# A change to a kernel

A Trainium2 kernel in Tile for eight cores. Each change is traced through the code before it is run; then its result is given, and at the end why.

## The inputs

From the reference program:

~~~python
D_MODEL = 1024
BATCH = 1
SEQ = 512
DEPTH = 1
GRID_W = 64
HEAD_DIM = 64
NA_HEADS = 8
NA_WIN_H = 8
NA_WIN_W = 16
GQA_HEADS = 8
GQA_KV_HEADS = 2
Q_BLOCK = 128
ROPE_THETA = 10000.0
PEER_HEADS = 8
PEER_NKEYS = 128
PEER_EXPERTS = PEER_NKEYS * PEER_NKEYS
PEER_QDIM = 256
PEER_HALF = PEER_QDIM // 2
PEER_TOPK = 16
PEER_CHUNK = 128
EPS = 1e-6
NA_WIDTH = NA_HEADS * HEAD_DIM
GQA_Q_WIDTH = GQA_HEADS * HEAD_DIM
GQA_KV_WIDTH = GQA_KV_HEADS * HEAD_DIM
IN_SPLITS = (NA_WIDTH, NA_WIDTH, NA_WIDTH, GQA_Q_WIDTH, GQA_KV_WIDTH, GQA_KV_WIDTH, D_MODEL, D_MODEL)
IN_WIDTH = sum(IN_SPLITS)
IN_SPLIT_POINTS = tuple(int(p) for p in np.cumsum(IN_SPLITS)[:-1])
kernel_name = "hybrid_natten_gqa_peer_encoder"
_drawn_inputs = setup_float32
def setup_float32(seed: int = 0) -> dict:
    key = jax.random.key(0)
    ks = jax.random.split(key, 16)
    f32 = jnp.float32
    nrm = lambda k, shape, scale: jax.random.normal(k, shape, f32) * scale
    return {
        "x": nrm(ks[0], (BATCH, SEQ, D_MODEL), 1.0),
        "norm1_g": 1.0 + nrm(ks[1], (DEPTH, D_MODEL), 0.1),
        "w_in": nrm(ks[2], (DEPTH, D_MODEL, IN_WIDTH), D_MODEL ** -0.5),
        "na_rpb": nrm(ks[3], (DEPTH, NA_HEADS, 2 * NA_WIN_H - 1, 2 * NA_WIN_W - 1), 0.5),
        "gqa_q_norm_g": 1.0 + nrm(ks[4], (DEPTH, HEAD_DIM), 0.1),
        "gqa_k_norm_g": 1.0 + nrm(ks[5], (DEPTH, HEAD_DIM), 0.1),
        "w_proj_a": nrm(ks[6], (DEPTH, NA_WIDTH, D_MODEL), NA_WIDTH ** -0.5),
        "w_proj_b": nrm(ks[7], (DEPTH, GQA_Q_WIDTH, D_MODEL), GQA_Q_WIDTH ** -0.5),
        "w_out": nrm(ks[8], (DEPTH, D_MODEL, D_MODEL), D_MODEL ** -0.5),
        "norm2_g": 1.0 + nrm(ks[9], (DEPTH, D_MODEL), 0.1),
        "peer_w_q": nrm(ks[10], (DEPTH, D_MODEL, PEER_HEADS * PEER_QDIM), D_MODEL ** -0.5),
        "peer_sub_keys": nrm(ks[11], (DEPTH, PEER_HEADS, 2, PEER_NKEYS, PEER_HALF), PEER_HALF ** -0.5),
        "peer_u": nrm(ks[12], (DEPTH, PEER_EXPERTS, D_MODEL), D_MODEL ** -0.5),
        "peer_v": nrm(ks[13], (DEPTH, PEER_EXPERTS, D_MODEL), PEER_HEADS ** -0.5),
        "norm_f_g": 1.0 + nrm(ks[14], (D_MODEL,), 0.1),
    }
def setup_float32(seed=0):
    import zlib
    import numpy as np
    out = dict(_drawn_inputs(seed))
    spreads = {}
    factors = {'gqa_q_norm_g': 4.656, 'gqa_k_norm_g': 4.395}
    for name, (base, spread) in spreads.items():
        noise = np.random.default_rng([zlib.crc32(name.encode()), seed]).standard_normal(out[name].shape)
        drawn = base * np.exp(spread * noise) if base else spread * noise
        out[name] = jnp.asarray(drawn.astype(out[name].dtype))
    for name, factor in factors.items():
        out[name] = (out[name] * factor).astype(out[name].dtype)
    return out
def setup_inputs():
    return {k: jnp.asarray(v).astype(jnp.bfloat16) for k, v in setup_float32(0).items()}
~~~

## The kernel

This version passes the check below. Parts that the changes do not touch are left out, as marked.

~~~python
import numpy as np
import ml_dtypes
from concourse import mybir
import concourse.bass as bass
from concourse.kernels.custom_comms.mesh import tile_mesh_alltoall_device, tile_mesh_allgather_device
BF = mybir.dt.bfloat16
F32 = mybir.dt.float32
U32 = mybir.dt.uint32
I32 = mybir.dt.int32
SYNC = mybir.DependencyInfo(mybir.DependencyClass.Sync, mybir.DependencyReason.DATA)
ALL = [list(range(8))]
A8 = ("core_a", "core_b", "hbm")
ACT = mybir.ActivationFunctionType
OP = mybir.AluOpType
AX = mybir.AxisListType
NEG = -1e30
EPS = 1e-6
# ... lines 18 to 25 left out
def _tables():
# ... lines 27 to 40 left out
    cb = np.concatenate([np.eye(128, dtype=np.float32), np.ones((128, 128), np.float32), iota, msk], 1)
    return np.ascontiguousarray(rope, dtype=np.float32), cb.astype(bf)
def kernel(tc, ins, outs):
    nc = tc.nc
    V, S, T, P = nc.vector, nc.scalar, nc.tensor, nc.gpsimd
    rope_np, cb_np = _tables()
    rope_d = nc.inline_tensor(rope_np, name="ropetab")
    cb_d = nc.inline_tensor(cb_np, name="cbtab")
    pid = nc.sync.partition_id()
    kvo = (pid // 4) * 64
    with (
# ... lines 52 to 57 stand in the diff
        cur = {"k": 0, "a": 0, "w": 0, "q": 0, "u": 0}
        K0 = 16384
        base = {"k": 0, "t": K0, "u": K0 + 32768, "q": K0 + 65536, "w": K0 + 98304, "a": K0 + 131072}
        def mk(name, shape, dt, reg, at=None):
            n = int(np.prod(shape[1:])) * esz[dt]
            n = (n + 31) // 32 * 32
            if at is None:
                at = cur[reg]
                cur[reg] += n
            MX[reg] = max(MX.get(reg, (0, '')), (at + n, name))
            return sb.tile(shape, dt, name=name, tag=name, offset=base[reg] + at)
        def tp(name):
            return ps.tile([128, 1024], BF, name=name, tag="tp", bufs=2)
        def mm(name):
            return ps.tile([128, 512], F32, name=name, tag="mm", bufs=6)
        def bcast(ap, shape):
            return ap.to_broadcast(shape)
        cb = mk("cb", [128, 448], BF, "k")
        ident, ones, iota, wmask = cb[:, 0:128], cb[:, 128:256], cb[:, 256:384], cb[:, 384:448]
        identf = mk("identf", [128, 128], F32, "k")
        onesf = mk("onesf", [128, 128], F32, "k")
        gro = mk("gro", [24, 128], BF, "k")
        gcol = mk("gcol", [128, 24], F32, "k")
        g1f, g2f, gff = gcol[:, 0:8], gcol[:, 8:16], gcol[:, 16:24]
        iou = mk("iou", [128, 128], U32, "k")
        code = mk("code", [128, 80], U32, "k")
        keys = mk("keys", [128, 2, 128], BF, "k")
# ... lines 85 to 90 stand in the diff
        whi = mk("whi", [128, 8, 640], BF, "a")
        wlo = mk("wlo", [128, 8, 128], BF, "a")
        ropet = mk("ropet", [128, 2, 4, 64], F32, "a")
        gqk = mk("gqk", [128, 2, 64], BF, "a")
        ropeC = mk("ropeC", [128, 4, 2, 64], F32, "a")
# ... lines 96 to 211 stand in the diff
            gsw = gqk[:, j, :].rearrange("p (s h i) -> p s h i", s=2, h=2)
            for h in range(2):
                for s in range(2):
                    P.tensor_tensor(
# ... lines 216 to 313 stand in the diff
        V.tensor_copy(xownT[:].rearrange("p n t -> p (n t)"), t[:, 0:512])
        t = tp("kt")
# ... lines 316 to 375 stand in the diff
        a_c = cur["a"]
        cur["a"] = 24576
        rtt = {}
        for ch in range(2):
            rtt[ch] = dict(
                sc=rt(f"sc{ch}", [128, 4, 128], U32), tmp=rt(f"tmp{ch}", [128, 4, 128], F32),
# ... lines 382 to 385 left out
        for ch in range(2):
            cur["a"] = (40960, a_c)[ch]
            rtt[ch].update(
                v16=rt(f"v16{ch}", [128, 4, 16], F32), i16=rt(f"i16{ch}", [128, 4, 16], U32), if16=rt(f"if16{ch}", [128, 4, 16], BF),
                bs=rt(f"bs{ch}", [128, 2, 16], F32), ab=rt(f"ab{ch}", [128, 2, 2, 16], U32),
                abf=rt(f"abf{ch}", [128, 4, 16], BF), oh=rt(f"oh{ch}", [128, 64, 16], BF), pr=rt(f"pr{ch}", [128, 64, 16], BF),
                ij=rt(f"ij{ch}", [128, 4, 16], BF), gg=rt(f"gg{ch}", [128, 2, 16], BF), dif=rt(f"dif{ch}", [128, 2, 16], F32),
                th=rt(f"th{ch}", [128, 2, 16], F32), dn=rt(f"dn{ch}", [128, 2, 16], F32), z=rt(f"z{ch}", [128, 2], F32),
# ... lines 394 to 406 stand in the diff
            v = d["v16"]
            for g in range(4):
                V.max(v[:, g, 0:8], scf[:, g, :])
                V.match_replace(d["tmp"][:, g, :], v[:, g, 0:8], scf[:, g, :], -3e38)
                V.max(v[:, g, 8:16], d["tmp"][:, g, :])
            V.tensor_scalar(d["i16"][:], v[:].bitcast(U32), 127, None, OP.bitwise_and)
# ... lines 413 to 434 left out
            V.tensor_tensor(d["pr"][:].rearrange("p (g k) a -> p g k a", g=4), d["oh"][:].rearrange("p (g k) a -> p g k a", g=4),
                            d["if16"][:].unsqueeze(2).to_broadcast([128, 4, 16, 16]), OP.mult)
            with nc.allow_low_precision("exact integers below 128"):
                V.tensor_reduce(d["ij"][:].rearrange("p g k -> p (g k)"), d["pr"][:], AX.X, OP.add)
            V.tensor_scalar(d["dn"][:], d["th"][:], -1.0, 1.0, OP.mult, OP.add)
            V.reciprocal(d["dn"][:], d["dn"][:])
            V.scalar_tensor_tensor(d["th"][:], d["th"][:], 1.0, d["dn"][:], OP.add, OP.mult)
# ... lines 442 to 447 stand in the diff
                    src = d["gg"][:, m, :] if q == 2 else d["ij"][:, m * 2 + q, :]
                    T.transpose(t[0:16, (q * 2 + m) * 128:(q * 2 + m + 1) * 128], src, ident)
            V.tensor_copy(d["snd"][:], t[0:16, 0:768].rearrange("p (q s t) -> p s q t", q=3, s=8))
# ... lines 451 to 469 stand in the diff
                pz = mm(f"pact{i}")
# ... lines 471 to 485 stand in the diff
        fin = []
        for c in range(2):
            fin.append(dict(
                x2=mk(f"x2{c}", [128, 8, 32], F32, "a", at=1024 + c * 4096), sq=mk(f"fsq{c}", [128, 8, 32], BF, "a", at=2048 + c * 4096),
                rs=mk(f"frs{c}", [128, 32], F32, "a", at=2560 + c * 4096), ys=mk(f"ys{c}", [128, 256], BF, "a", at=2688 + c * 4096),
                x2g=mk(f"x2g{c}", [128, 8, 32], F32, "a", at=3200 + c * 4096), rv=mk(f"frv{c}", [128, 32], F32, "a", at=4224 + c * 4096),
# ... lines 492 to 504 stand in the diff
                    n = n2 * 2 + nn
                    for i in range(16):
                        T.matmul(po[:, nn * 256:(nn + 1) * 256], lhsT=vt[i // 4][:, i % 4, n * 128:(n + 1) * 128], rhs=h[:, i, :], start=(i == 0), stop=(i == 15))
                (V.tensor_copy if n2 % 2 == 0 else S.copy)(
                    osend[ch][:, :, n2 * 2:n2 * 2 + 2, :], po[:].rearrange("p (n s t) -> p s n t", n=2, s=8))
            tile_mesh_alltoall_device(tc, orv[ch][:], osend[ch][:].rearrange("p s n t -> p s (n t)"), replica_groups=ALL)
        def finish(ch):
# ... lines 512 to 514 left out
            for r in range(8):
                T.matmul(pr[:, 0:256], lhsT=ident, rhs=orv[ch][:, r, :], start=(r == 0), stop=(r == 7))
            V.tensor_tensor(f["x2"][:], pr[:, 0:256].rearrange("p (n t) -> p n t", n=8), x1T[:, :, ts], OP.add)
            S.activation(f["sq"][:], f["x2"][:], ACT.Square)
            V.tensor_tensor(f["x2g"][:], f["x2"][:], gff.unsqueeze(2).to_broadcast([128, 8, 32]), OP.mult)
            p2 = mm(f"pf{ch}")
# ... lines 521 to 527 stand in the diff
                q, nn = n // 2, n % 2
                T.transpose(t[q * 32:(q + 1) * 32, nn * 128:(nn + 1) * 128], yl[ch][:, n, :], ident, tile_position=(0, q * 32))
            V.tensor_copy(f["ys"][:], t[:, 0:256])
            tile_mesh_allgather_device(tc, yr[ch][:], f["ys"][:], "R P F -> S P R F", replica_groups=ALL)
# ... lines 532 to 538 stand in the diff
~~~

## The check

Each version is built for the chip and then run in the instruction-level simulator with its race detector on. The run must end, and the outputs must be finite and agree with the reference within bounds. A version can fail by a data race, a semaphore race, a deadlock, NaN or inf, wrong values, a read of memory that it has not written, or a refusal by the build. The simulator fills memory that was never written with NaN and refuses most reads of bytes that still belong to an earlier tile. Tile gives a tile its slot at its first write; tiles of one tag take their slots in the order in which the code first writes them, while other ready work may be reordered; a deadlock over slots is found when the kernel is built.

## Change 1, to the kernel above

~~~diff
--- before.py
+++ after.py
@@ -52,6 +52,7 @@
         tc.sbuf_pool(name="sb", bufs=1) as sb,
         tc.psum_pool(name="ps", bufs=1) as ps,
         tc.tile_pool(name="dr", bufs=1, space=bass.MemoryType.DRAM) as dr,
+        tc.manual_schedule(),
     ):
         esz = {BF: 2, F32: 4, U32: 4, I32: 4}
         MX = {}
@@ -85,6 +86,7 @@
         KT = mk("KT", [128, 2, 128], BF, "k")
         x1T = mk("x1T", [128, 8, 64], F32, "k")
         xownT = mk("xownT", [128, 8, 64], BF, "k")
+        xown = mk("xown", [64, 1024], BF, "k")
         x = mk("x", [128, 4, 1024], BF, "a")
         xT = mk("xT", [128, 8, 512], BF, "a")
         wr = mk("wr", [128, 8, 640], BF, "a")
@@ -96,116 +98,112 @@
         ropeS = mk("ropeS", [128, 4, 2, 64], F32, "a")
         T2 = mk("T2", [128, 14, 64], BF, "a")
         zrow = mk("zrow", [128, 128], BF, "a")
+        wab = mk("wab", [128, 8, 1024], BF, "w")
+        wout = mk("wout", [128, 8, 1024], BF, "w")
+        un = [mk(f"un{i}", [128, 4, 1024], BF, "u") for i in range(4)]
+        uT = sb.tile([128, 8, 2048], BF, name="uT", tag="uT", offset=base["t"])
+        wq = mk("wq", [128, 8, 256], BF, "q")
+        dum = mk("dum", [128, 8], F32, "k")
+        zd = dr.tile([15, 8192], BF, name="zd")
         xin = ins["x"][0].rearrange("(a p) d -> p a d", p=128)
         w_in = ins["w_in"][0].rearrange("(n p) c -> p n c", p=128)
-        for a in range(2):
-            nc.sync.dma_start(out=x[:, 2 * a:2 * a + 2, :], in_=xin[:, 2 * a:2 * a + 2, :])
-        nc.scalar.dma_start(out=cb[:], in_=cb_d[:, :])
+        u_in = ins["peer_u"][0].rearrange("(i p) d -> p i d", p=128)
+        v_in = ins["peer_v"][0].rearrange("(i p) d -> p i d", p=128)
+        D = nc.sync.dma_start
+        def wload(lo, n, off):
+            D(out=wr[:, :, lo:lo + n], in_=w_in[:, :, bass.ds(off, n)])
+        D(out=x[:, 0, :], in_=xin[:, 0, :])
+        D(out=cb[:], in_=cb_d[:, :])
+        for a in range(1, 4):
+            D(out=x[:, a, :], in_=xin[:, a, :])
         for j, g in enumerate((ins["norm1_g"][0], ins["norm2_g"][0], ins["norm_f_g"])):
-            nc.scalar.dma_start(out=gro[j * 8:j * 8 + 8, :], in_=g.rearrange("(n p) -> n p", p=128))
+            D(out=gro[j * 8:j * 8 + 8, :], in_=g.rearrange("(n p) -> n p", p=128))
         P.memset(zrow[0:15, :], NEG)
-        nc.scalar.dma_start(out=zrow[0:15, 48:79], in_=ins["na_rpb"][0, 0])
-        nc.sync.dma_start(out=wr[:, :, 192:256], in_=w_in[:, :, bass.ds(pid * 64 + 1536, 64)])
-        for j in range(2):
-            nc.sync.dma_start(out=wr[:, :, 256 + 64 * j:320 + 64 * j], in_=w_in[:, :, bass.ds(kvo + 2048 + 128 * j, 64)])
-        for j in (2, 0, 1):
-            nc.sync.dma_start(out=wr[:, :, 64 * j:64 * j + 64], in_=w_in[:, :, bass.ds(pid * 64 + 512 * j, 64)])
-        zd = dr.tile([15, 8192], BF, name="zd")
-        nc.scalar.dma_start(out=zd[:, :].rearrange("x (r s) -> x r s", s=128), in_=zrow[0:15, :].unsqueeze(1).to_broadcast([15, 64, 128]))
-        nc.scalar.dma_start(out=ropet[:], in_=rope_d[:, :, :, :])
-        nc.scalar.dma_start(out=gqk[:, 0, :], in_=ins["gqa_q_norm_g"][0:1, :].to_broadcast([128, 64]))
-        nc.scalar.dma_start(out=gqk[:, 1, :], in_=ins["gqa_k_norm_g"][0:1, :].to_broadcast([128, 64]))
+        D(out=zrow[0:15, 48:79], in_=ins["na_rpb"][0, 0])
+        wload(192, 64, pid * 64 + 1536)
+        wload(256, 64, kvo + 2048)
+        wload(320, 64, kvo + 2176)
+        wload(128, 64, pid * 64 + 1024)
+        D(out=zd[:, :].rearrange("x (r s) -> x r s", s=128), in_=zrow[0:15, :].unsqueeze(1).to_broadcast([15, 64, 128]))
+        D(out=ropet[:], in_=rope_d[:, :, :, :])
+        D(out=gqk[:, 0, :], in_=ins["gqa_q_norm_g"][0:1, :].to_broadcast([128, 64]))
+        D(out=gqk[:, 1, :], in_=ins["gqa_k_norm_g"][0:1, :].to_broadcast([128, 64]))
+        wload(0, 64, pid * 64)
+        wload(64, 64, pid * 64 + 512)
         for rr in range(2):
-            nc.scalar.dma_start(
+            D(
                 out=T2[64 * rr:64 * rr + 64, :, :],
                 in_=zd[1 - rr:15 - rr, 63:8191].rearrange("x (c s) -> c x s", s=127)[:, :, 0:64],
             )
-        for j in range(2):
-            wlast = nc.sync.dma_start(out=wr[:, :, 384 + 128 * j:512 + 128 * j], in_=w_in[:, :, bass.ds(pid * 128 + 2304 + 1024 * j, 128)])
-        xown = mk("xown", [64, 1024], BF, "k")
-        wab = mk("wab", [128, 8, 1024], BF, "w")
-        wout = mk("wout", [128, 8, 1024], BF, "w")
-        u_in = ins["peer_u"][0].rearrange("(i p) d -> p i d", p=128)
-        v_in = ins["peer_v"][0].rearrange("(i p) d -> p i d", p=128)
-        un = [mk(f"un{i}", [128, 4, 1024], BF, "u") for i in range(4)]
-        wq = mk("wq", [128, 8, 256], BF, "q")
-        def late_loads(after):
-            first = nc.sync.dma_start(out=xown[:], in_=ins["x"][0, bass.ds(pid * 64, 64), :])
-            tc.add_manual_dep(first.ins, after.ins.name, SYNC, reason="load order")
-            nc.sync.dma_start(out=wab[0:64], in_=ins["w_proj_a"][0].rearrange("(r p) d -> p r d", p=64))
-            nc.sync.dma_start(out=wab[64:128], in_=ins["w_proj_b"][0].rearrange("(r p) d -> p r d", p=64))
-            nc.sync.dma_start(out=wout[:], in_=ins["w_out"][0].rearrange("(n p) d -> p n d", p=128))
-            nc.sync.dma_start(out=keys[:], in_=ins["peer_sub_keys"][0, 0].rearrange("p n c -> n p c"))
-            nc.sync.dma_start(out=wq[:], in_=ins["peer_w_q"][0].rearrange("(n p) c -> p n c", p=128))
-            for i in range(4):
-                nc.sync.dma_start(out=un[i][:], in_=u_in[:, 4 * i:4 * i + 4, :])
+        wload(384, 128, pid * 128 + 2304)
+        wload(512, 128, pid * 128 + 3328)
+        D(out=un[0][:], in_=u_in[:, 0:4, :])
+        D(out=wab[0:64], in_=ins["w_proj_a"][0].rearrange("(r p) d -> p r d", p=64))
+        D(out=wab[64:128], in_=ins["w_proj_b"][0].rearrange("(r p) d -> p r d", p=64))
+        D(out=xown[:], in_=ins["x"][0, bass.ds(pid * 64, 64), :])
+        D(out=keys[:], in_=ins["peer_sub_keys"][0, 0].rearrange("p n c -> n p c"))
+        D(out=wq[:], in_=ins["peer_w_q"][0].rearrange("(n p) c -> p n c", p=128))
+        V.memset(dum[:], 0.0)
+        V.memset(onesf[:], 1.0)
+        S.activation(dum[:], dum[:], ACT.Exp)
         P.iota(iou[:], [[1, 128]], base=0, channel_multiplier=0)
         P.iota(code[:, 0:64], [[16, 8], [1, 8]], base=0, channel_multiplier=0)
         P.iota(code[:, 64:72], [[1, 8]], base=8, channel_multiplier=0)
         P.iota(code[:, 72:80], [[16, 8]], base=128, channel_multiplier=0)
-        V.memset(onesf[:], 1.0)
         V.tensor_copy(identf[:], ident)
-        def rsqrt(y, v, tmp):
+        def rsqrt_steps(y, v, tmp):
             yi, ti = y.bitcast(I32), tmp.bitcast(U32)
-            V.tensor_scalar(ti, v.bitcast(U32), 1, None, OP.logical_shift_right)
-            V.tensor_scalar(yi, tmp.bitcast(I32), -1.0, float(0x5F3759DF), OP.mult, OP.add)
+            out = [
+                lambda: V.tensor_scalar(ti, v.bitcast(U32), 1, None, OP.logical_shift_right),
+                lambda: V.tensor_scalar(yi, tmp.bitcast(I32), -1.0, float(0x5F3759DF), OP.mult, OP.add),
+            ]
             for _ in range(3):
-                V.tensor_tensor(tmp, y, y, OP.mult)
-                V.scalar_tensor_tensor(tmp, tmp, -0.5, v, OP.mult, OP.mult)
-                V.scalar_tensor_tensor(y, tmp, 1.5, y, OP.add, OP.mult)
-        Ta = base["a"]
+                out += [
+                    lambda: V.tensor_tensor(tmp, y, y, OP.mult),
+                    lambda: V.scalar_tensor_tensor(tmp, tmp, -0.5, v, OP.mult, OP.mult),
+                    lambda: V.scalar_tensor_tensor(y, tmp, 1.5, y, OP.add, OP.mult),
+                ]
+            return out
+        def weave(main, fill):
+            fill = list(fill)
+            for m in main:
+                m()
+                if fill:
+                    fill.pop(0)()
+            for f in fill:
+                f()
         ssq = mk("ssq", [128, 4], F32, "k")
-        sqj = mk("sqj", [128, 1024], BF, "a", at=26624)
-        for a in range(4):
-            S.activation(sqj[:], x[:, a, :], ACT.Square, accum_out=ssq[:, a:a + 1])
+        sqj = mk("sqj", [128, 1024], BF, "t", at=0)
         rstd = mk("rstd", [128, 4], F32, "k")
         vv = mk("vv", [128, 8], F32, "k")
         vt_ = mk("vt_", [128, 8], F32, "k")
-        V.tensor_scalar(vv[:, 0:4], ssq[:], 1.0 / 1024, EPS, OP.mult, OP.add)
-        rsqrt(rstd[:], vv[:, 0:4], vt_[:, 0:4])
+        for a in range(4):
+            t = tp(f"xt{a}")
+            for n in range(8):
+                T.transpose(t[:, n * 128:(n + 1) * 128], x[:, a, n * 128:(n + 1) * 128], ident)
+            V.tensor_copy(xT[:, :, a * 128:(a + 1) * 128], t[:].rearrange("p (n t) -> p n t", n=8))
+            S.activation(sqj[:], x[:, a, :], ACT.Square, accum_out=ssq[:, a:a + 1])
         gtp = tp("gtp")
         T.transpose(gtp[:, 0:24], gro[:], ident[0:24, 0:24])
         V.tensor_copy(gcol[:], gtp[:, 0:24])
-        for a in range(4):
-            t = tp(f"xt{a}")
-            for n in range(8):
-                T.transpose(t[:, n * 128:(n + 1) * 128], x[:, a, n * 128:(n + 1) * 128], ident)
-            (V.tensor_copy if a % 2 == 0 else S.copy)(xT[:, :, a * 128:(a + 1) * 128], t[:].rearrange("p (n t) -> p n t", n=8))
-        for n in range(8):
-            V.tensor_scalar(whi[:, n, 192:384], wr[:, n, 192:384], g1f[:, n:n + 1], None, OP.mult)
-            V.scalar_tensor_tensor(wlo[:, n, :], wr[:, n, 192:320], g1f[:, n:n + 1], whi[:, n, 192:320], OP.mult, OP.subtract)
-        for n in range(8):
-            V.tensor_scalar(whi[:, n, 0:192], wr[:, n, 0:192], g1f[:, n:n + 1], None, OP.mult)
-        for n in range(8):
-            wscale = V.tensor_scalar(whi[:, n, 384:640], wr[:, n, 384:640], g1f[:, n:n + 1], None, OP.mult)
-        late_loads(wscale)
+        def wsc(lo, hi, n):
+            return lambda: V.tensor_scalar(whi[:, n, lo:hi], wr[:, n, lo:hi], g1f[:, n:n + 1], None, OP.mult)
         dgo = cur["a"]
         dg = mk("dg", [128, 4, 128], F32, "a")
         Rb = mk("Rb", [128, 512], F32, "a")
-        rbp = mm("rbp")
+        def wl(n):
+            return lambda: V.scalar_tensor_tensor(wlo[:, n, :], wr[:, n, 192:320], g1f[:, n:n + 1], whi[:, n, 192:320], OP.mult, OP.subtract)
+        def dgs(a):
+            return lambda: V.tensor_scalar(dg[:, a, :], identf[:], rstd[:, a:a + 1], None, OP.mult)
+        pre = [lambda: V.tensor_scalar(vv[:, 0:4], ssq[:], 1.0 / 1024, EPS, OP.mult, OP.add)]
+        pre += rsqrt_steps(rstd[:], vv[:, 0:4], vt_[:, 0:4])
+        weave([f for n in range(8) for f in (wsc(192, 320, n), wl(n))], pre)
         for a in range(4):
-            V.tensor_scalar(dg[:, a, :], identf[:], rstd[:, a:a + 1], None, OP.mult)
-            T.matmul(rbp[:, a * 128:(a + 1) * 128], lhsT=onesf[:], rhs=dg[:, a, :], start=True, stop=True)
-        S.copy(Rb[:], rbp[:])
-        Vt = mk("Vt", [128, 4, 128], BF, "a")
-        qk32 = mk("qk32", [128, 4, 2, 64], F32, "a")
-        for a in range(4):
-            pp = mm(f"nat{a}")
-            for n in range(8):
-                T.matmul(pp[:, 0:128].rearrange("p (a b) -> p a b", b=64), lhsT=xT[:, n, a * 128:(a + 1) * 128], rhs=whi[:, n, 128:512].rearrange("p (a b) -> p a b", b=192)[:, :, 0:64], start=(n == 0), stop=(n == 7))
-            for n in range(8):
-                T.matmul(pp[:, 128:256], lhsT=xT[:, n, a * 128:(a + 1) * 128], rhs=whi[:, n, 192:320], start=(n == 0), stop=False)
-                T.matmul(pp[:, 128:256], lhsT=xT[:, n, a * 128:(a + 1) * 128], rhs=wlo[:, n, :], start=False, stop=(n == 7))
-            S.activation(Vt[:, a, :], pp[:, 0:128], ACT.Copy, scale=rstd[:, a:a + 1])
-            V.tensor_copy(qk32[:, a], pp[:, 128:256].rearrange("p (a d) -> p a d", a=2))
-        qaT = mk("qaT", [64, 512], BF, "a")
-        kaT = mk("kaT", [64, 512], BF, "a")
-        send1 = mk("send1", [128, 8, 192], BF, "a")
-        pq = mm("pqk")
+            dgs(a)()
         for n in range(8):
-            T.matmul(pq[:], lhsT=whi[:, n, 0:128], rhs=xT[:, n, :], start=(n == 0), stop=(n == 7))
-        V.scalar_tensor_tensor(qaT[:], pq[0:64, :], 0.125, Rb[0:64, :], OP.mult, OP.mult)
-        V.tensor_tensor(kaT[:], pq[64:128, :], Rb[64:128, :], OP.mult)
+            V.tensor_scalar(whi[:, n, 320:384], wr[:, n, 320:384], g1f[:, n:n + 1], None, OP.mult)
+        for n in range(8):
+            V.tensor_scalar(whi[:, n, 128:192], wr[:, n, 128:192], g1f[:, n:n + 1], None, OP.mult)
         CS = [128, 4, 64]
         for j in range(2):
             P.tensor_tensor(ropeC[:, :, j, :], ropet[:, 0], gqk[:, j, :].unsqueeze(1).to_broadcast(CS), OP.mult)
@@ -216,98 +214,179 @@
                         ropeS[:, :, j, s * 32 + h * 16:s * 32 + h * 16 + 16],
                         ropet[:, 1, :, s * 32 + h * 16:s * 32 + h * 16 + 16],
                         gsw[:, s, 1 - h, :].unsqueeze(1).to_broadcast([128, 4, 16]), OP.mult)
-        AO = 0
-        sq32 = mk("sq32", [128, 8, 64], F32, "a", at=AO)
-        qn = mk("qn", [128, 8, 64], F32, "a", at=AO + 2048)
-        t1 = mk("t1", [128, 8, 64], F32, "a", at=AO + 4096)
-        t2 = mk("t2", [128, 8, 64], F32, "a", at=AO + 6144)
+        P.tensor_tensor(T2[:], T2[:], wmask.unsqueeze(1).to_broadcast([128, 14, 64]), OP.add)
+        T2f = T2[:].rearrange("p x w -> p (x w)")
+        Vt = mk("Vt", [128, 4, 128], BF, "a")
+        nat = mm("nat")
+        for a in range(4):
+            ns = slice(a * 128, (a + 1) * 128)
+            for n in range(8):
+                T.matmul(nat[:, ns], lhsT=xT[:, n, ns], rhs=whi[:, n, 192:320], start=(n == 0), stop=False)
+                T.matmul(nat[:, ns], lhsT=xT[:, n, ns], rhs=wlo[:, n, :], start=False, stop=(n == 7))
+        rbp = mm("rbp")
+        for a in range(4):
+            T.matmul(rbp[:, a * 128:(a + 1) * 128], lhsT=onesf[:], rhs=dg[:, a, :], start=True, stop=True)
+        S.copy(Rb[:], rbp[:])
+        vps = mm("vps")
+        for a in range(4):
+            ns = slice(a * 128, (a + 1) * 128)
+            for n in range(8):
+                T.matmul(vps[:, ns].rearrange("p (a b) -> p a b", b=64), lhsT=xT[:, n, ns], rhs=whi[:, n, 128:512].rearrange("p (a b) -> p a b", b=192)[:, :, 0:64], start=(n == 0), stop=(n == 7))
+        for a in range(4):
+            S.activation(Vt[:, a, :], vps[:, a * 128:(a + 1) * 128], ACT.Copy, scale=rstd[:, a:a + 1])
+        qaT = mk("qaT", [64, 512], BF, "a")
+        kaT = mk("kaT", [64, 512], BF, "a")
+        qk32 = mk("qk32", [128, 4, 2, 64], F32, "a")
+        send1 = mk("send1", [128, 8, 192], BF, "a")
+        sq32 = mk("sq32", [128, 8, 64], F32, "a", at=0)
+        qn = mk("qn", [128, 8, 64], F32, "a", at=2048)
+        t1 = mk("t1", [128, 8, 64], F32, "a", at=4096)
+        t2 = mk("t2", [128, 8, 64], F32, "a", at=6144)
         ms = mk("ms", [128, 4, 2], F32, "k")
         r2 = mk("r2", [128, 4], F32, "k")
+        msf = ms[:].rearrange("p a j -> p (a j)")
         qkv = qk32[:].rearrange("p a j d -> p (a j) d")
-        V.tensor_tensor(sq32[:], qkv, qkv, OP.mult)
-        V.tensor_reduce(ms[:].rearrange("p a j -> p (a j)"), sq32[:], AX.X, OP.add)
-        V.scalar_tensor_tensor(r2[:], rstd[:], 1.0 / 64, rstd[:], OP.mult, OP.mult)
-        V.tensor_tensor(ms[:], ms[:], r2[:].unsqueeze(2).to_broadcast([128, 4, 2]), OP.mult)
-        V.tensor_scalar(vv[:], ms[:].rearrange("p a j -> p (a j)"), EPS, None, OP.add)
-        rsqrt(ms[:].rearrange("p a j -> p (a j)"), vv[:], vt_[:])
-        V.tensor_tensor(ms[:], ms[:], rstd[:].unsqueeze(2).to_broadcast([128, 4, 2]), OP.mult)
-        V.tensor_tensor(qn[:], qkv, ms[:].rearrange("p a j -> p (a j)").unsqueeze(2).to_broadcast([128, 8, 64]), OP.mult)
-        V.tensor_tensor(t1[:], qn[:], ropeC[:].rearrange("p a j d -> p (a j) d"), OP.mult)
-        qv = qn[:].rearrange("p b (s h i) -> p (b s) h i", s=2, h=2)
+        natv = nat[:].rearrange("p (b d) -> p b d", d=64)
+        for n in range(8):
+            V.tensor_scalar(whi[:, n, 0:128], wr[:, n, 0:128], g1f[:, n:n + 1], None, OP.mult)
+        pq = mm("pqk")
+        for n in range(8):
+            T.matmul(pq[:], lhsT=whi[:, n, 0:128], rhs=xT[:, n, :], start=(n == 0), stop=(n == 7))
+        S.copy(qk32[:].rearrange("p a j d -> p (a j d)"), nat[:])
+        qv = qk32[:].rearrange("p a j (s h i) -> p (a j s) h i", s=2, h=2)
         sv = ropeS[:].rearrange("p a j (s h i) -> p (a j s) h i", s=2, h=2)
         tv = t2[:].rearrange("p b (s h i) -> p (b s) h i", s=2, h=2)
-        for h in range(2):
-            P.tensor_tensor(tv[:, :, h, :], qv[:, :, 1 - h, :], sv[:, :, h, :], OP.mult)
-        V.tensor_tensor(t1[:], t1[:], t2[:], OP.add)
-        r32 = t1[:].rearrange("p (a j) d -> p a j d", j=2)
+        P.tensor_tensor(tv[:, :, 0, :], qv[:, :, 1, :], sv[:, :, 0, :], OP.mult)
+        V.scalar_tensor_tensor(r2[:], rstd[:], 1.0 / 64, rstd[:], OP.mult, OP.mult)
+        V.tensor_tensor(sq32[:], qkv, qkv, OP.mult)
+        V.tensor_reduce(msf, sq32[:], AX.X, OP.add)
+        chain = [
+            lambda: V.tensor_tensor(ms[:], ms[:], r2[:].unsqueeze(2).to_broadcast([128, 4, 2]), OP.mult),
+            lambda: V.tensor_scalar(vv[:], msf, EPS, None, OP.add),
+        ] + rsqrt_steps(msf, vv[:], vt_[:]) + [
+            lambda: V.tensor_tensor(ms[:], ms[:], rstd[:].unsqueeze(2).to_broadcast([128, 4, 2]), OP.mult),
+        ]
+        fill = [
+            lambda: V.tensor_tensor(t1[:], qkv, ropeC[:].rearrange("p a j d -> p (a j) d"), OP.mult),
+            lambda: V.tensor_tensor(tv[:, :, 1, :], qv[:, :, 0, :], sv[:, :, 1, :], OP.mult),
+            lambda: V.tensor_tensor(t1[:], t1[:], t2[:], OP.add),
+            lambda: V.scalar_tensor_tensor(qaT[:], pq[0:64, :], 0.125, Rb[0:64, :], OP.mult, OP.mult),
+            lambda: V.tensor_tensor(kaT[:], pq[64:128, :], Rb[64:128, :], OP.mult),
+        ]
+        weave(chain, fill)
+        V.tensor_tensor(qn[:], t1[:], msf.unsqueeze(2).to_broadcast([128, 8, 64]), OP.mult)
+        r32 = qn[:].rearrange("p (a j) d -> p a j d", j=2)
         X1 = mk("X1", [128, 4, 2, 64], BF, "a")
         X2 = mk("X2", [128, 4, 2, 64], BF, "a")
         X3 = mk("X3", [128, 4, 64], BF, "a")
         V.tensor_copy(X1[:, :, 0, :], r32[:, :, 0, :])
         V.tensor_copy(X2[:, :, 0, :], r32[:, :, 1, :])
-        S.copy(X2[:, :, 1, :], r32[:, :, 1, :])
         V.tensor_tensor(X1[:, :, 1, :], r32[:, :, 0, :], X1[:, :, 0, :], OP.subtract)
         V.tensor_tensor(X3[:], r32[:, :, 1, :], X2[:, :, 0, :], OP.subtract)
         X1T = mk("X1T", [128, 512], BF, "a")
         X2T = mk("X2T", [128, 512], BF, "a")
         X3T = mk("X3T", [64, 512], BF, "a")
+        Pm = [mk(f"Pm{i}", [128, 4, 512], BF, "a", at=16384 + i * 4096) for i in range(2)]
+        PT = [mk(f"PT{i}", [128, 4, 4, 128], BF, "a", at=8192 + i * 4096) for i in range(2)]
+        nmx = mk("nmx", [128, 2, 4], F32, "k")
+        nms = mk("nms", [128, 2, 4], F32, "k")
+        sm = mk("sm", [128, 4, 2], F32, "k")
+        yn = mk("yn", [128, 4, 128], BF, "a", at=26624)
+        spt = {}
+        def score(at, j):
+            sp = spt[at, j] = mm(f"s{at}{j}")
+            js = slice(j * 128, (j + 1) * 128)
+            if at == 0:
+                T.matmul(sp[:], lhsT=qaT[:, js], rhs=kaT[:], start=True, stop=False)
+                T.matmul(sp[:], lhsT=ident, rhs=T2f[:, (6 - 2 * j) * 64:(14 - 2 * j) * 64], start=False, stop=True)
+            else:
+                T.matmul(sp[:], lhsT=X1T[:, js], rhs=X2T[:], start=True, stop=False)
+                T.matmul(sp[:], lhsT=X1T[0:64, js], rhs=X3T[:], start=False, stop=True)
+        def smx(at, j):
+            sp = spt[at, j]
+            sc = 1.0 if at == 0 else 0.125
+            V.tensor_reduce(nmx[:, at, j:j + 1], sp[:], AX.X, OP.max)
+            V.tensor_scalar(nms[:, at, j:j + 1], nmx[:, at, j:j + 1], -sc, None, OP.mult)
+            S.activation(Pm[at][:, j, :], sp[:], ACT.Exp, bias=nms[:, at, j:j + 1], scale=sc, accum_out=sm[:, j, at:at + 1])
+        def ptr(at, jj):
+            t = tp(f"pt{at}{jj}")
+            for j in range(2):
+                for k in range(4):
+                    T.transpose(t[:, (j * 4 + k) * 128:(j * 4 + k + 1) * 128], Pm[at][:, 2 * jj + j, k * 128:(k + 1) * 128], ident)
+            (V.tensor_copy if jj == 0 else S.copy)(PT[at][:, 2 * jj:2 * jj + 2].rearrange("p j k q -> p (j k q)"), t[:])
+        def av(at, py):
+            for j in range(4):
+                for k in range(4):
+                    T.matmul(py[:, j * 64:j * 64 + 64], lhsT=PT[at][:, j, k, :], rhs=Vt[:, k, at * 64:at * 64 + 64], start=(k == 0), stop=(k == 3))
+        def norm_y(at, py):
+            V.reciprocal(sm[:, :, at], sm[:, :, at])
+            V.tensor_tensor(yn[:, :, at * 64:at * 64 + 64], py[:, 0:256].rearrange("p (j d) -> p j d", d=64),
+                            sm[:, :, at:at + 1].to_broadcast([128, 4, 64]), OP.mult)
+        uev = [0]
+        def u_tile(i, eng):
+            t = tp(f"ut{i}")
+            for n in range(8):
+                T.transpose(t[:, n * 128:(n + 1) * 128], un[i // 4][:, i % 4, n * 128:(n + 1) * 128], ident)
+            (S.copy if eng else V.tensor_copy)(uT[:, :, i * 128:(i + 1) * 128], t[:].rearrange("p (n e) -> p n e", n=8))
+        gt = [mk(f"gt{gi}", [128, 512], F32, "a", at=(24576, dgo)[gi]) for gi in range(2)]
+        def gate(gi):
+            pg = mm(f"pg{gi}")
+            for n in range(8):
+                T.matmul(pg[:], lhsT=whi[:, n, 384 + gi * 128:512 + gi * 128], rhs=xT[:, n, :], start=(n == 0), stop=(n == 7))
+            V.tensor_tensor(gt[gi][:], pg[:], Rb[:], OP.mult)
+            S.activation(send1[:, :, 64 + gi * 64:128 + gi * 64], gt[gi][:].rearrange("p (s t) -> p s t", s=8), ACT.Tanh, scale=0.5)
+        for n in range(8):
+            S.activation(whi[:, n, 384:640], wr[:, n, 384:640], ACT.Copy, scale=g1f[:, n:n + 1])
+        score(0, 0)
+        score(0, 1)
+        smx(0, 0)
+        S.copy(X2[:, :, 1, :], r32[:, :, 1, :])
         tx = tp("tx")
         ty = tp("ty")
         for a in range(4):
             T.transpose(tx[:, a * 128:(a + 1) * 128], X1[:, a].rearrange("p j d -> p (j d)"), ident)
             T.transpose(tx[:, 512 + a * 128:512 + (a + 1) * 128], X2[:, a].rearrange("p j d -> p (j d)"), ident)
             T.transpose(ty[0:64, a * 128:(a + 1) * 128], X3[:, a], ident)
+        smx(0, 1)
         V.tensor_copy(X1T[:], tx[:, 0:512])
         S.copy(X2T[:], tx[:, 512:1024])
         V.tensor_copy(X3T[:], ty[0:64, 0:512])
-        V.tensor_tensor(T2[:], T2[:], wmask.unsqueeze(1).to_broadcast([128, 14, 64]), OP.add)
-        T2f = T2[:].rearrange("p x w -> p (x w)")
-        for gi in range(2):
-            pg = mm(f"pg{gi}")
-            for n in range(8):
-                T.matmul(pg[:], lhsT=whi[:, n, 384 + gi * 128:512 + gi * 128], rhs=xT[:, n, :], start=(n == 0), stop=(n == 7))
-            gt = mk(f"gt{gi}", [128, 512], F32, "a", at=(24576, dgo)[gi])
-            V.tensor_tensor(gt[:], pg[:], Rb[:], OP.mult)
-            S.activation(send1[:, :, 64 + gi * 64:128 + gi * 64], gt[:].rearrange("p (s t) -> p s t", s=8), ACT.Tanh, scale=0.5)
-        Pm = [mk(f"Pm{i}", [128, 4, 512], BF, "a", at=16384 + i * 4096) for i in range(2)]
-        PT = [mk(f"PT{i}", [128, 4, 4, 128], BF, "a", at=8192 + i * 4096) for i in range(2)]
-        nmx = mk("nmx", [128, 2, 4], F32, "k")
-        nms = mk("nms", [128, 2, 4], F32, "k")
-        sm = mk("sm", [128, 4, 2], F32, "k")
-        py = mm("py")
-        for at in range(2):
-            for j in range(4):
-                sp = mm(f"s{at}{j}")
-                js = slice(j * 128, (j + 1) * 128)
-                if at == 0:
-                    T.matmul(sp[:], lhsT=qaT[:, js], rhs=kaT[:], start=True, stop=False)
-                    T.matmul(sp[:], lhsT=ident, rhs=T2f[:, (6 - 2 * j) * 64:(14 - 2 * j) * 64], start=False, stop=True)
-                else:
-                    T.matmul(sp[:], lhsT=X1T[:, js], rhs=X2T[:], start=True, stop=False)
-                    T.matmul(sp[:], lhsT=X1T[0:64, js], rhs=X3T[:], start=False, stop=True)
-                sc = 1.0 if at == 0 else 0.125
-                V.tensor_reduce(nmx[:, at, j:j + 1], sp[:], AX.X, OP.max)
-                V.tensor_scalar(nms[:, at, j:j + 1], nmx[:, at, j:j + 1], -sc, None, OP.mult)
-                S.activation(Pm[at][:, j, :], sp[:], ACT.Exp, bias=nms[:, at, j:j + 1], scale=sc, accum_out=sm[:, j, at:at + 1])
-            for jj in range(2):
-                t = tp(f"pt{at}{jj}")
-                for j in range(2):
-                    for k in range(4):
-                        T.transpose(t[:, (j * 4 + k) * 128:(j * 4 + k + 1) * 128], Pm[at][:, 2 * jj + j, k * 128:(k + 1) * 128], ident)
-                (V.tensor_copy if jj == 0 else S.copy)(PT[at][:, 2 * jj:2 * jj + 2].rearrange("p j k q -> p (j k q)"), t[:])
-            for j in range(4):
-                for k in range(4):
-                    T.matmul(py[:, j * 128 + at * 64:j * 128 + at * 64 + 64], lhsT=PT[at][:, j, k, :], rhs=Vt[:, k, at * 64:at * 64 + 64], start=(k == 0), stop=(k == 3))
-        V.reciprocal(sm[:], sm[:])
-        yn = mk("yn", [128, 4, 128], BF, "a", at=26624)
-        V.tensor_tensor(yn[:].rearrange("p j (a d) -> p (j a) d", a=2), py[:].rearrange("p (b d) -> p b d", d=64),
-                        sm[:].rearrange("p j a -> p (j a)").unsqueeze(2).to_broadcast([128, 8, 64]), OP.mult)
+        score(0, 2)
+        score(0, 3)
+        smx(0, 2)
+        smx(0, 3)
+        score(1, 0)
+        score(1, 1)
+        smx(1, 0)
+        ptr(0, 0)
+        smx(1, 1)
+        score(1, 2)
+        score(1, 3)
+        smx(1, 2)
+        gate(0)
+        smx(1, 3)
+        gate(1)
+        ptr(0, 1)
+        S.activation(dum[:], dum[:], ACT.Gelu)
+        ptr(1, 0)
+        py0 = mm("py0")
+        av(0, py0)
+        norm_y(0, py0)
+        ptr(1, 1)
+        py1 = mm("py1")
+        av(1, py1)
+        norm_y(1, py1)
         t = tp("yt")
         for j in range(4):
             T.transpose(t[:, j * 128:(j + 1) * 128], yn[:, j, :], ident)
-        V.tensor_copy(send1[:, :, 0:64], t[:, 0:512].rearrange("p (s t) -> p s t", s=8))
+        sent = V.tensor_copy(send1[:, :, 0:64], t[:, 0:512].rearrange("p (s t) -> p s t", s=8))
         recv1 = mk("recv1", [128, 8, 192], BF, "a", at=4096)
         tile_mesh_alltoall_device(tc, recv1[:], send1[:], replica_groups=ALL)
+        wo_in = ins["w_out"][0].rearrange("(n p) d -> p n d", p=128)
+        l1 = D(out=wout[:, :, 0:512], in_=wo_in[:, :, 0:512])
+        tc.add_manual_dep(l1.ins, sent.ins.name, SYNC, reason="load order")
+        D(out=wout[:, :, 512:1024], in_=wo_in[:, :, 512:1024])
+        D(out=un[1][:], in_=u_in[:, 4:8, :])
         t = tp("xo")
         for n in range(8):
             T.transpose(t[:, n * 64:(n + 1) * 64], xown[:, n * 128:(n + 1) * 128], ident[0:64, 0:64])
@@ -316,60 +395,64 @@
         for k in range(2):
             T.transpose(t[:, k * 128:(k + 1) * 128], keys[:, k, :], ident)
         S.copy(KT[:].rearrange("p k n -> p (k n)"), t[:, 0:256])
-        uT = sb.tile([128, 8, 2048], BF, name="uT", tag="uT", offset=base["t"])
-        def u_tile(i):
-            t = tp(f"ut{i}")
-            for n in range(8):
-                T.transpose(t[:, n * 128:(n + 1) * 128], un[i // 4][:, i % 4, n * 128:(n + 1) * 128], ident)
-            S.copy(uT[:, :, i * 128:(i + 1) * 128], t[:].rearrange("p (n e) -> p n e", n=8))
+        for i in range(4):
+            u_tile(i, i % 2)
         cur["a"] = 40960
-        m1 = mk("m1", [128, 512], F32, "a")
-        m2 = mk("m2", [128, 512], F32, "a")
+        m1 = mk("m1", [128, 2, 256], F32, "a")
+        m2 = mk("m2", [128, 2, 256], F32, "a")
         mT = mk("mT", [128, 8, 64], BF, "a")
-        pa, pb = mm("pa"), mm("pb")
-        for n in range(8):
-            for r in range(8):
-                for pz, lo in ((pa, 0), (pb, 64)):
-                    T.matmul(pz[:, n * 64:(n + 1) * 64], lhsT=wab[lo:lo + 64, r, n * 128:(n + 1) * 128], rhs=recv1[lo:lo + 64, r, 0:64], start=(r == 0), stop=(r == 7))
-        V.scalar_tensor_tensor(m1[:].rearrange("p (r t) -> p r t", r=8), recv1[:, :, 64:128], 1.0, pa[:].rearrange("p (r t) -> p r t", r=8), OP.add, OP.mult)
-        V.scalar_tensor_tensor(m2[:].rearrange("p (r t) -> p r t", r=8), recv1[:, :, 128:192], 1.0, pb[:].rearrange("p (r t) -> p r t", r=8), OP.add, OP.mult)
-        V.tensor_tensor(mT[:].rearrange("p r t -> p (r t)"), m1[:], m2[:], OP.add)
-        px = mm("px")
-        for n in range(8):
-            for k in range(8):
-                T.matmul(px[:, n * 64:(n + 1) * 64], lhsT=wout[:, k, n * 128:(n + 1) * 128], rhs=mT[:, k, :], start=(k == 0), stop=(k == 7))
-        x1f = x1T[:].rearrange("p n t -> p (n t)")
-        V.scalar_tensor_tensor(x1f, px[:], 0.5, xownT[:].rearrange("p n t -> p (n t)"), OP.mult, OP.add)
+        for h in range(2):
+            pa, pb = mm(f"pa{h}"), mm(f"pb{h}")
+            hs = slice(4 * h, 4 * h + 4)
+            for n in range(4):
+                for r in range(8):
+                    for pz, lo in ((pa, 0), (pb, 64)):
+                        T.matmul(pz[:, n * 64:(n + 1) * 64], lhsT=wab[lo:lo + 64, r, (4 * h + n) * 128:(4 * h + n + 1) * 128], rhs=recv1[lo:lo + 64, r, 0:64], start=(r == 0), stop=(r == 7))
+            V.scalar_tensor_tensor(m1[:, h].rearrange("p (r t) -> p r t", r=4), recv1[:, hs, 64:128], 1.0, pa[:, 0:256].rearrange("p (r t) -> p r t", r=4), OP.add, OP.mult)
+            V.scalar_tensor_tensor(m2[:, h].rearrange("p (r t) -> p r t", r=4), recv1[:, hs, 128:192], 1.0, pb[:, 0:256].rearrange("p (r t) -> p r t", r=4), OP.add, OP.mult)
+            V.tensor_tensor(mT[:, hs].rearrange("p r t -> p (r t)"), m1[:, h], m2[:, h], OP.add)
+        u_tile(4, 1)
         sqb = mk("sqb", [128, 8, 64], BF, "a")
-        S.activation(sqb[:].rearrange("p n t -> p (n t)"), x1f, ACT.Square)
         x1g = mk("x1g", [128, 8, 64], F32, "a")
-        V.tensor_tensor(x1g[:], x1T[:], g2f.unsqueeze(2).to_broadcast([128, 8, 64]), OP.mult)
         pss = mm("pss")
+        for h in range(2):
+            hs = slice(4 * h, 4 * h + 4)
+            px = mm(f"px{h}")
+            for n in range(4):
+                for k in range(8):
+                    T.matmul(px[:, n * 64:(n + 1) * 64], lhsT=wout[:, k, (4 * h + n) * 128:(4 * h + n + 1) * 128], rhs=mT[:, k, :], start=(k == 0), stop=(k == 7))
+            V.scalar_tensor_tensor(x1T[:, hs], px[:, 0:256].rearrange("p (n t) -> p n t", n=4), 0.5, xownT[:, hs], OP.mult, OP.add)
+            S.activation(sqb[:, hs], x1T[:, hs], ACT.Square)
+            V.tensor_tensor(x1g[:, hs], x1T[:, hs], g2f[:, hs].unsqueeze(2).to_broadcast([128, 4, 64]), OP.mult)
         for n in range(8):
             T.matmul(pss[:, 0:64], lhsT=ones, rhs=sqb[:, n, :], start=(n == 0), stop=(n == 7))
         rs2 = mk("rs2", [128, 64], F32, "a")
         rv = mk("rv", [128, 64], F32, "a")
         rt_ = mk("rt_", [128, 64], F32, "a")
         V.tensor_scalar(rv[:], pss[:, 0:64], 1.0 / 1024, EPS, OP.mult, OP.add)
-        rsqrt(rs2[:], rv[:], rt_[:])
+        for f in rsqrt_steps(rs2[:], rv[:], rt_[:]):
+            f()
         x1nT = mk("x1nT", [128, 8, 64], BF, "a")
-        V.tensor_tensor(x1nT[:], x1g[:], rs2[:].unsqueeze(1).to_broadcast([128, 8, 64]), OP.mult)
+        normed = V.tensor_tensor(x1nT[:], x1g[:], rs2[:].unsqueeze(1).to_broadcast([128, 8, 64]), OP.mult)
         xg = mk("xg", [128, 8, 8, 64], BF, "a", at=0)
         tile_mesh_allgather_device(tc, xg[:].rearrange("p r n t -> p r (n t)"), x1nT[:].rearrange("p n t -> p (n t)"), "R P F -> S P R F", replica_groups=ALL)
-        for i in range(16):
-            u_tile(i)
-        qT = mk("qT", [128, 2, 2, 8, 32], BF, "a")
-        for p in range(2):
-            pqq = mm(f"pq{p}")
-            for n in range(8):
-                T.matmul(pqq[:].rearrange("p (r t) -> p r t", r=8), lhsT=wq[:, n, p * 128:(p + 1) * 128], rhs=xg[:, :, n, :], start=(n == 0), stop=(n == 7))
-            (V.tensor_copy if p == 0 else S.copy)(qT[:, p], pqq[:].rearrange("p (r c t) -> p c r t", r=8, c=2))
-        act = mk("act", [128, 16, 512], BF, "a", at=8192)
+        l2 = D(out=un[2][:], in_=u_in[:, 8:12, :])
+        tc.add_manual_dep(l2.ins, normed.ins.name, SYNC, reason="load order")
+        D(out=un[3][:], in_=u_in[:, 12:16, :])
+        for i in range(5, 8):
+            u_tile(i, i % 2)
         iotaF = mk("iotaF", [128, 128, 32], BF, "w", at=0)
         Aoh = mk("Aoh", [128, 128, 32], BF, "w", at=8192)
         Boh = mk("Boh", [128, 128, 32], BF, "w", at=16384)
         hid1 = mk("hid1", [128, 16, 256], BF, "w", at=24576)
         P.tensor_copy(iotaF[:], iota.unsqueeze(2).to_broadcast([128, 128, 32]))
+        qT = mk("qT", [128, 2, 2, 8, 32], BF, "a")
+        for p in range(2):
+            pqq = mm(f"pq{p}")
+            for n in range(8):
+                T.matmul(pqq[:].rearrange("p (r t) -> p r t", r=8), lhsT=wq[:, n, p * 128:(p + 1) * 128], rhs=xg[:, :, n, :], start=(n == 0), stop=(n == 7))
+            (V.tensor_copy if p == 1 else S.copy)(qT[:, p], pqq[:].rearrange("p (r c t) -> p c r t", r=8, c=2))
+        act = mk("act", [128, 16, 512], BF, "a", at=8192)
         def rt(name, shape, dt):
             return mk(name, shape, dt, "a")
         a_lim = 40960
@@ -394,13 +477,16 @@
                 snd=rt(f"snd{ch}", [16, 8, 3, 32], BF), idx=rt(f"idx{ch}", [128, 3, 32], BF),
             )
         osend = [mk(f"osend{ch}", [128, 8, 8, 32], BF, "q", at=ch * 8192) for ch in range(2)]
-        def routing(ch):
-            d = rtt[ch]
-            psc = mm(f"psc{ch}")
+        pscs = {}
+        def key_scores(ch):
+            psc = pscs[ch] = mm(f"psc{ch}")
             for m in range(2):
                 for p in range(2):
                     g = m * 2 + p
                     T.matmul(psc[:, g * 128:(g + 1) * 128], lhsT=qT[:, p, ch, m * 4:m * 4 + 4, :].rearrange("p r t -> p (r t)"), rhs=KT[:, p, :], start=True, stop=True)
+        def routing(ch):
+            d = rtt[ch]
+            psc = pscs[ch]
             V.scalar_tensor_tensor(d["sc"][:], psc[:].bitcast(U32).rearrange("p (g n) -> p g n", g=4), 0xFFFFFF80,
                                    iou[:].unsqueeze(1).to_broadcast([128, 4, 128]), OP.bitwise_and, OP.bitwise_or)
             scf = d["sc"][:].bitcast(F32)
@@ -442,6 +528,8 @@
             V.tensor_reduce(d["z"][:], d["th"][:], AX.X, OP.add)
             V.reciprocal(d["z"][:], d["z"][:])
             V.tensor_tensor(d["gg"][:], d["th"][:], d["z"][:].unsqueeze(2).to_broadcast([128, 2, 16]), OP.mult)
+        def send_idx(ch):
+            d = rtt[ch]
             t = tp(f"ix{ch}")
             for q in range(3):
                 for m in range(2):
@@ -451,19 +539,20 @@
             tile_mesh_alltoall_device(tc, d["idx"][:].rearrange("p q t -> p (q t)"), d["snd"][:].rearrange("p s q t -> p s (q t)"), "R k S f -> S (R k) f", replica_groups=ALL)
         gs = [mk(f"gsend{c}", [128, 8, 16, 32], BF, "q", at=c * 8192) for c in range(2)]
         gr = [mk(f"grecv{c}", [128, 8, 16, 32], BF, "q", at=16384 + c * 8192) for c in range(2)]
-        def build(ch):
+        def onehots(ch):
             d = rtt[ch]
             sh = [128, 128, 32]
             V.tensor_tensor(Aoh[:], iotaF[:], d["idx"][:, 0, :].unsqueeze(1).to_broadcast(sh), OP.is_equal)
             V.tensor_tensor(Boh[:], iotaF[:], d["idx"][:, 1, :].unsqueeze(1).to_broadcast(sh), OP.is_equal)
             V.tensor_tensor(Boh[:], Boh[:], d["idx"][:, 2, :].unsqueeze(1).to_broadcast(sh), OP.mult)
-            for b in range(8):
-                pg = mm(f"pG{ch}{b}")
-                for k in range(4):
-                    tt = b * 4 + k
-                    T.matmul(pg[:, k * 128:(k + 1) * 128], lhsT=Boh[:, :, tt], rhs=Aoh[:, :, tt], start=True, stop=True)
-                (V.tensor_copy if b % 4 == 3 else S.copy)(
-                    gs[ch][:].rearrange("p s i t -> p (s i) t")[:, :, b * 4:(b + 1) * 4], pg[:].rearrange("p (t i) -> p i t", t=4))
+        def build_mm(ch, b):
+            pg = mm(f"pG{ch}{b}")
+            for k in range(4):
+                tt = b * 4 + k
+                T.matmul(pg[:, k * 128:(k + 1) * 128], lhsT=Boh[:, :, tt], rhs=Aoh[:, :, tt], start=True, stop=True)
+            (V.tensor_copy if b % 4 == 3 else S.copy)(
+                gs[ch][:].rearrange("p s i t -> p (s i) t")[:, :, b * 4:(b + 1) * 4], pg[:].rearrange("p (t i) -> p i t", t=4))
+        def send_g(ch):
             tile_mesh_alltoall_device(tc, gr[ch][:].rearrange("p r i t -> p r (i t)"), gs[ch][:].rearrange("p s i t -> p s (i t)"), replica_groups=ALL)
         def act_tiles(lo, hi):
             for i in range(lo, hi):
@@ -471,15 +560,6 @@
                 for n in range(8):
                     T.matmul(pz[:].rearrange("p (r t) -> p r t", r=8), lhsT=uT[:, n, i * 128:(i + 1) * 128], rhs=xg[:, :, n, :], start=(n == 0), stop=(n == 7))
                 S.activation(act[:, i, :], pz[:], ACT.Gelu)
-        routing(0)
-        act_tiles(0, 16)
-        cur["u"] = 0
-        vt = [mk(f"vt{i}", [128, 4, 1024], BF, "u") for i in range(4)]
-        for i in range(4):
-            nc.sync.dma_start(out=vt[i][:], in_=v_in[:, 4 * i:4 * i + 4, :])
-        build(0)
-        routing(1)
-        build(1)
         hid = [mk("hid0", [128, 16, 256], BF, "a", at=24576), hid1]
         orv = [mk(f"orv{c}", [128, 8, 256], BF, "a", at=24576 + 8192 + c * 4096) for c in range(2)]
         yl = [mk(f"yl{c}", [128, 8, 32], BF, "a", at=c * 512) for c in range(2)]
@@ -492,13 +572,15 @@
                 rt=mk(f"frt{c}", [128, 32], F32, "a", at=4352 + c * 4096),
             ))
         yr = [mk(f"yr{c}", [128, 8, 256], BF, "a", at=8192 + 2048 + c * 4096) for c in range(2)]
-        def experts(ch):
+        def gate_act(ch):
             h = hid[ch]
             for q in range(4):
                 V.tensor_tensor(
                     h[:, q * 4:q * 4 + 4, :].rearrange("p i (r t) -> p i r t", r=8),
                     act[:, q * 4:q * 4 + 4, :].rearrange("p i (r t) -> p i r t", r=8)[:, :, :, ch * 32:(ch + 1) * 32],
                     gr[ch][:, :, q * 4:q * 4 + 4, :].rearrange("p r i t -> p i r t"), OP.mult)
+        def experts(ch):
+            h = hid[ch]
             for n2 in range(4):
                 po = mm(f"po{ch}{n2}")
                 for nn in range(2):
@@ -521,7 +603,8 @@
             for n in range(8):
                 T.matmul(p2[:, 0:32], lhsT=ones, rhs=f["sq"][:, n, :], start=(n == 0), stop=(n == 7))
             V.tensor_scalar(f["rv"][:], p2[:, 0:32], 1.0 / 1024, EPS, OP.mult, OP.add)
-            rsqrt(f["rs"][:], f["rv"][:], f["rt"][:])
+            for g in rsqrt_steps(f["rs"][:], f["rv"][:], f["rt"][:]):
+                g()
             V.tensor_tensor(yl[ch][:], f["x2g"][:], f["rs"][:].unsqueeze(1).to_broadcast([128, 8, 32]), OP.mult)
             t = tp(f"yt{ch}")
             for n in range(8):
@@ -532,7 +615,39 @@
             ov = outs[0][0].rearrange("(r c t) (q f) -> c q t r f", c=2, t=32, q=4)
             for q in range(4):
                 nc.sync.dma_start(out=ov[ch, q], in_=yr[ch][q * 32:(q + 1) * 32])
+        key_scores(0)
+        key_scores(1)
+        act_tiles(0, 4)
+        routing(0)
+        act_tiles(4, 6)
+        send_idx(0)
+        for i in range(8, 12):
+            u_tile(i, 1)
+            act_tiles(i - 2, i - 1)
+        routing(1)
+        act_tiles(10, 12)
+        send_idx(1)
+        for i in range(12, 14):
+            u_tile(i, 1)
+        act_tiles(12, 14)
+        onehots(0)
+        for b in range(8):
+            build_mm(0, b)
+        send_g(0)
+        for i in range(14, 16):
+            u_tile(i, 1)
+        act_tiles(14, 16)
+        cur["u"] = 0
+        vt = [mk(f"vt{i}", [128, 4, 1024], BF, "u") for i in range(4)]
+        for i in range(4):
+            D(out=vt[i][:], in_=v_in[:, 4 * i:4 * i + 4, :])
+        onehots(1)
+        for b in range(8):
+            build_mm(1, b)
+        send_g(1)
+        gate_act(0)
         experts(0)
+        gate_act(1)
         experts(1)
         finish(0)
         finish(1)
~~~

### Trace

1. The diff, in order.
   - Pools: `tc.manual_schedule()` is entered.
   - Front: `xown`, `wab`, `wout`, `un`, `uT`, `wq` are made earlier and `dum` is new; loads go through `D` on SP; `rsqrt` becomes `rsqrt_steps` plus `weave`; `sqj` moves to region "t".
   - Projections: `nat`, `rbp`, `vps`, `pqk` take one bank each of tag "mm"; rope now precedes the normalisation.
   - Attention: `score`, `smx`, `ptr`, `gate`, `av`, `norm_y` are interleaved; `py` splits into `py0` and `py1`.
   - Loads: `wout`, `un[1..3]` move behind manual dependencies.
   - Middle: `pa`, `pb`, `px` are halved; `u_tile` is spread out.
   - Tail: `routing`, `build` and `experts` are split and reordered.

2. Space in region "a" (base 147456, about 65,400 bytes to about 208 KiB). `x` 0–8192, `xT` 8192–16384, `wr` 16384–26624, `whi` 26624–36864, `wlo` to 38912, `ropet` 40960, `gqk` 41216, `ropeC` 43264, `ropeS` 45312, `T2` 47104, `zrow` 47360. Then `dgo` = 47360, `dg` 49408, `Rb` 51456, `Vt` 52480, `qaT` 53504, `kaT` 54528, `qk32` 56576, `send1` 59648, `X1`–`X3` 62208, `X1T`–`X3T` 65280. That leaves about 100 bytes. `dum` adds 32 bytes to "k". `sqj` passes `at=0`, so the missing "t" key of `cur` is never used.

3. Does the interleaved rsqrt see its inputs? The first `weave` has 16 main steps and 2 + 9 + 1 = 12 fill steps, so `rstd` is complete before `dgs(a)()`. The second has 14 main and 5 fill steps; `t1 += t2` is fill step three, after both halves of `t2` are written, one by GpSimd and one by VectorE. Rope is linear and the scale is per (row, head), so `qn = t1 * msf` gives the same numbers up to rounding. This closes.

4. PSUM groups. `nat[:, ns]` opens at `n == 0` for each `a` and finishes before the next `a` opens. The Trainium skill's PSUM page says a `first_mm` clears bits, not data, so finished columns survive. `vps`, `rbp` and the halved `pa`, `pb`, `px` likewise hold one open group per bank. This closes.

5. Engine legality. `P.tensor_tensor(T2...)` and the GpSimd half of `t2` read SBUF only: `nat` is first copied to `qk32`. `dum` is memset before `Exp` and `Gelu` read it. Matmuls take SBUF operands. No refusal here.

6. Overlays before attention. `sq32`, `qn`, `t1`, `t2` (0–8192) reuse `x`, whose last readers are the `xt` transposes and `Square`, earlier in code. `Pm[0]` at 16384 and `Pm[1]` at 20480 reuse `wr`; the last `wr` read is `S.activation(whi[:, n, 384:640], wr[:, n, 384:640], ...)`, which stands before `smx(0, 0)`. `gt[0]` at 24576 follows it too, and `gt[1]` reuses `dg`, read by `rbp` long before.

7. `PT[0]` stands `at=8192`, 4096 bytes, so 8192–12288; `PT[1]` is 12288–16384. Both lie on `xT`. Who reads `xT` last? `gate`: `T.matmul(pg[:], lhsT=whi[...], rhs=xT[:, n, :], ...)`. The new call order is `ptr(0, 0)`, `smx(1, 1)`, `score(1, 2)`, `score(1, 3)`, `smx(1, 2)`, `gate(0)`, `smx(1, 3)`, `gate(1)`. In the earlier code both gates stood before any `PT` write.

8. Question: does anything let `ptr(0, 0)` write first? Its copy writes `PT[0][:, 0:2]`, bytes 8192–10240, where `xT[:, 0:2, :]` lives. `gate(0)` and `gate(1)` read `xT[:, 0, :]` and `xT[:, 1, :]` afterwards. `PT[0]` gets its slot at this first write, and the bytes come free only when all accessors of `xT` are done, `gate(1)` included. Under the manual schedule the written order is the order: the copy needs a release that stands behind it.

9. Could engines run past it? If order binds only within each engine, VectorE stops at the copy while TensorE proceeds: `s11`, `s12`, `s13`, `pg0`, `pg1` need five of six "mm" slots, `s10` being freed by its own `Exp`. TensorE would reach `gate(1)`, release `xT`, and VectorE would resume. So engine queues alone give no cycle. It depends on whether slots are granted in the one written order, in which case the grant at `ptr(0, 0)` can never be met. The printed lines do not settle how `manual_schedule` grants slots.

10. Other overlays. `yn` at 26624 reuses `whi`, after `gate(1)`. `recv1` at 4096 reuses `t1` and `t2`, finished. `xg` at 0 follows `recv1`. `act` at 8192–24576 follows `PT` and `Pm`. `iotaF`, `Aoh`, `Boh` follow `wab` and `wout`. All have their last readers earlier in code, so step 7 is the only inversion.

11. Tail. `u_tile` covers 0–3, 4, 5–7, 8–11, 12–13, 14–15; `act_tiles` covers 0–3, 4–5, 6–9, 10–11, 12–13, 14–15, each after its `uT` columns. `vt` reuses `un` after tile 15. `psc0` and `psc1` hold two "mm" slots while activations cycle through four. `gs` and `osend` follow their releases; `hid[0]` follows `routing(1)`. `send_idx(0)` precedes `onehots(0)`. Nothing stalls here.

12. Load dependencies. `l1` waits on `sent` and `l2` on `normed`, both VectorE writes that need nothing behind them on SP. No cycle.

13. Weighing: the arithmetic, spaces and tail close. What stays open is `PT[0]` claiming `xT`'s bytes in code order before both gates read `xT`. With a fixed order, the likely result is a slot wait that never ends, found when the kernel is built; a granted overwrite would instead make the gate read bytes of another tile. An engine-wise order would let it pass. The forecast is a deadlock over that slot, with real doubt left by step 9.

Verdict before the run: it deadlocks (chance of passing: 36 in 100).

### Result

The version passed the check.

## Why change 1 passed

A near version read memory that it had not written, or went out of bounds:

~~~text
concourse.bass_interp.WorkerFailure: Worker process crashed during simulation: 1 (exit code 1), 2 (exit code 1), 3 (exit code 1), 4 (exit code 1), 5 (exit code 1), 6 (exit code 1), 7 (exit code 1), 8 (exit code 1)
Worker 1 raised RuntimeError: Attempt to read data for sbuf tensor whi_121 (id: 21) accessed memory that's potentially conflicting with
- sqj_178 (line 69, id: 39)
(The other workers' errors are in this exception's `raised`, and on stderr.)
~~~

From that version to this one:

~~~diff
--- before.py
+++ after.py
@@ -174,5 +174,5 @@
                 f()
         ssq = mk("ssq", [128, 4], F32, "k")
-        sqj = mk("sqj", [128, 1024], BF, "a", at=26624)
+        sqj = mk("sqj", [128, 1024], BF, "t", at=0)
         rstd = mk("rstd", [128, 4], F32, "k")
         vv = mk("vv", [128, 8], F32, "k")
@@ -248,4 +248,6 @@
         qkv = qk32[:].rearrange("p a j d -> p (a j) d")
         natv = nat[:].rearrange("p (b d) -> p b d", d=64)
+        for n in range(8):
+            V.tensor_scalar(whi[:, n, 0:128], wr[:, n, 0:128], g1f[:, n:n + 1], None, OP.mult)
         pq = mm("pqk")
         for n in range(8):
@@ -256,7 +258,4 @@
         tv = t2[:].rearrange("p b (s h i) -> p (b s) h i", s=2, h=2)
         P.tensor_tensor(tv[:, :, 0, :], qv[:, :, 1, :], sv[:, :, 0, :], OP.mult)
-        V.tensor_scalar(whi[:, 0, 0:128], wr[:, 0, 0:128], g1f[:, 0:1], None, OP.mult)
-        for n in range(1, 8):
-            V.tensor_scalar(whi[:, n, 0:128], wr[:, n, 0:128], g1f[:, n:n + 1], None, OP.mult)
         V.scalar_tensor_tensor(r2[:], rstd[:], 1.0 / 64, rstd[:], OP.mult, OP.mult)
         V.tensor_tensor(sq32[:], qkv, qkv, OP.mult)
~~~

The rule, from the check's text and the near message: for most reads, the bytes must last have been written under the name of the tile that is read. The easiest break was `T.matmul(pq[:], lhsT=whi[:, n, 0:128], ...)`. In the change, the loop with `V.tensor_scalar(whi[:, n, 0:128], wr[:, n, 0:128], ...)` stands just before `pq = mm("pqk")`, so Tile sees write, then read, and orders them.

In the near version that scaling, written as one line for row 0 and a loop for the rest, stood after the `pq` matmuls. Their read of `whi` columns 0 to 127 had no earlier write. `sqj` then lay at 26624 to 28672, on the start of `whi`; row 0 of those columns is 26624 to 26880. No write to `whi` had replaced the `Square` output there, hence the message naming `whi` and `sqj`. It does not name the instruction, but every other read of `whi` has a write of its columns above it in the code, so the reader is the `pq` matmul. Moving `sqj` to region "t" alone would remove that name, leaving bytes that nothing had written (not run). The earlier kernel also had `sqj` at 26624, protected by scaling columns 0 to 191 before `pq`.

`PT[0]` on `xT` also holds: VectorE waits at the copy of `ptr(0, 0)`, while TensorE goes on to `gate(1)`; `s11`, `s12`, `s13`, `pg0`, `pg1` fit six banks.

On a chip. No chip run of this version is shown, and a pass in the simulator leaves that open.

The trace in hindsight. Step 8 went wrong in "the written order is the order", which assumed one order across engines, unchecked. Its other half is true: the copy does need a release that stands behind it in the code. `gate`'s matmuls stand behind the copy in code but on another queue, and depend on nothing from `PT[0]`. Step 9 had the right account: five live tiles after `s10` is freed, so TensorE reaches `gate(1)` and releases `xT`. Step 13 then set that aside for a grant rule that no printed line states. The suspected deadlock is therefore not in the passing version.

No step paired the `pq` read with a writer. Step 2 placed `whi` and `sqj`, and step 6 covered only overlays; columns 0 to 127 of `whi` were never followed, although the loop printed directly above `pq` would have closed the matter.

To carry over. When weight scaling is split into column ranges and moved among matmuls, pair each matmul's column range with a write that stands earlier in the code. For an overlay written before the old tile's last read in code, follow each engine's queue to that read before calling it a deadlock.
